# A change to a kernel

A Trainium2 kernel in raw Bass. Each change is traced through the code before it is run; then its result is given, and at the end why.

## The inputs

From the reference program:

~~~python
D_MODEL = 1024
BATCH = 1
SEQ = 2048
DEPTH = 1
CTX_LEN = 256
GRID_W = 64
EXPAND = 2
MIX_WIDTH = EXPAND * D_MODEL
HGRN_WIDTH = MIX_WIDTH // 2
FOURIER_WIDTH = MIX_WIDTH - HGRN_WIDTH
HGRN_HEAD_DIM = 128
HGRN_HEADS = HGRN_WIDTH // HGRN_HEAD_DIM
FOURIER_GROUPS = 4
FOURIER_GROUP_DIM = FOURIER_WIDTH // FOURIER_GROUPS
IN_WIDTH = 5 * HGRN_WIDTH + 2 * FOURIER_WIDTH
CHUNK = 32
POS_BASE = 10000.0
EPS = 1e-6
F_MIN = 1e-6
kernel_name = "hybrid_hgrn2_fnet_prefix"
F32 = jnp.float32
_drawn_inputs = setup_inputs
def setup_inputs(seed: int = 0) -> dict:
    key = jax.random.key(seed)
    ks = jax.random.split(key, 14)
    d = D_MODEL
    nrm = lambda k, s: jax.random.normal(k, s, dtype=F32)
    return {
        "x": nrm(ks[0], (BATCH, SEQ, d)),
        "c": nrm(ks[1], (BATCH, d)),
        "ctx": nrm(ks[2], (BATCH, CTX_LEN, d)),
        "c_ctx": nrm(ks[3], (d,)),
        "norm_w": 1.0 + 0.02 * nrm(ks[4], (DEPTH, d)),
        "w_ada": 0.5 * d ** -0.5 * nrm(ks[5], (DEPTH, d, 3 * d)),
        "b_ada": 0.01 * nrm(ks[6], (DEPTH, 3 * d)),
        "w_in": d ** -0.5 * nrm(ks[7], (DEPTH, d, IN_WIDTH)),
        "lower_bounds": 1.0 + 0.1 * nrm(ks[8], (2, DEPTH, HGRN_WIDTH)),
        "hgrn_norm_w": 1.0 + 0.02 * nrm(ks[9], (DEPTH, HGRN_WIDTH)),
        "w_fourier": FOURIER_GROUP_DIM ** -0.5 * nrm(ks[10], (DEPTH, FOURIER_GROUPS, FOURIER_GROUP_DIM, FOURIER_GROUP_DIM)),
        "b_fourier": 0.01 * nrm(ks[11], (DEPTH, FOURIER_WIDTH)),
        "w_out": MIX_WIDTH ** -0.5 * nrm(ks[12], (DEPTH, MIX_WIDTH, d)),
        "final_norm_w": 1.0 + 0.02 * nrm(ks[13], (d,)),
    }
def setup_inputs(seed=0):
    import zlib
    import numpy as np
    out = dict(_drawn_inputs(seed))
    spreads = {}
    factors = {'ctx': 51.148,
     'c_ctx': 64.0,
     'norm_w': 8.0,
     'b_ada': 8.0,
     'hgrn_norm_w': 27.864,
     'b_fourier': 51.017,
     'final_norm_w': 7.815}
    for name, (base, spread) in spreads.items():
        noise = np.random.default_rng([zlib.crc32(name.encode()), seed]).standard_normal(out[name].shape)
        drawn = base * np.exp(spread * noise) if base else spread * noise
        out[name] = __import__('jax').numpy.asarray(drawn.astype(out[name].dtype))
    for name, factor in factors.items():
        out[name] = (out[name] * factor).astype(out[name].dtype)
    return out
~~~

## The kernel

This version passes the check below. Parts that the changes do not touch are left out, as marked.

~~~python
from contextlib import ExitStack
import concourse.bass as bass
import numpy as np
from concourse import mybir
from concourse.alu_op_type import AluOpType as ALU
F32 = mybir.dt.float32
F32R = mybir.dt.float32r
U8 = mybir.dt.uint8
ACT = mybir.ActivationFunctionType
AX = mybir.AxisListType
P = 128
D = 1024
SEQ = 2048
# ... lines 14 to 16 left out
HEADS = 8
# ... lines 18 to 22 left out
NT = SEQ // P
# ... lines 24 to 75 left out
PIECES = {
# ... lines 77 to 80 left out
    "wave": (COL_U, ACT.Copy, 1.0),
# ... lines 82 to 87 left out
def front(nc, x_rows, ctx_rows, w_ada, w_in, conds, b_ada, b_ada_cols, norm_w_cols, bounds_cols, row_codes, col_code, masks_in,
          ident, masks, one_minus_lb, h_base, h_hi, h_lo, states, value_rows, gate_rows_a, pieces, gate_row):
    H = D // 2
    CT = CTX // P
# ... lines 92 to 110 left out
    TILES = NT + CT
    with Room(nc, "front") as r:
# ... lines 113 to 137 left out
        xs = [*stage0, *stage1, *stage2, *stage0, *stage_c]
# ... lines 139 to 148 left out
        stat = r.sb("stat", [P, TILES, 3])
# ... lines 150 to 157 left out
        x_in = [r.sem(f"x_in{t}", True) for t in range(TILES)]
# ... lines 159 to 161 left out
        (cleared, ident_done, consts_set, silu_done, exp_done, lb_done, row_done, rows_copied, vec_done, vec_added, mod_ready, coded, sq_done, root_done,
         inv_done, normed, turned, modulated, split_hi, split_done) = (r.sem(n, True) for n in (
             "cleared", "ident_done", "consts_set", "silu_done", "exp_done", "lb_done", "row_done", "rows_copied", "vec_done", "vec_added", "mod_ready", "coded",
             "sq_done", "root_done", "inv_done", "normed", "turned", "modulated", "split_hi", "split_done"))
# ... lines 166 to 173 left out
        FUNC = (ACT.Copy, ACT.Silu)
        def turn_of(h):
            return h if h else HEADS
        with nc.Block() as block:
            @block.gpsimd
            def _(pool):
                pool.memset(ident[:], 0.0).then_inc(cleared, 1)
                pool.wait_ge(cleared, 1)
                pool.affine_select(out=ident[:], in_=ident[:], compare_op=ALU.not_equal, fill=1.0, base=0,
                                   pattern=[[-1, P]], channel_multiplier=1).then_inc(ident_done, 1)
            @block.sync
            def _(sp):
                def load_x(t):
                    if t >= NT:
                        at = (t - NT) * P
                        sp.dma_start(xs[t][:], ctx_rows[at:at + P, :]).then_inc(x_in[t], DMA)
                    else:
                        at = t * P
                        sp.dma_start(xs[t][:], x_rows[at:at + P, :]).then_inc(x_in[t], DMA)
                        sp.dma_start(rows[t][:], row_codes[at:at + P, :]).then_inc(x_in[t], DMA)
                def load_mod(i):
                    for half in range(2):
                        ks = slice(half * KT // 2, (half + 1) * KT // 2)
                        sp.dma_start(w_mod[i][:, ks, :], ada_view[:, ks, i * GRP:(i + 1) * GRP]).then_inc(w_mod_in[2 * i + half], DMA)
                def load_block(at, p):
                    wait_count(sp, lo_done, p)
                    sp.dma_start(raw[:], w_view[:, :, at:at + W]).then_inc(w_here, DMA)
                def load_forget(h):
                    wait_count(sp, lo_done, block_c(h))
                    for d, c in enumerate((COL_ZF, COL_ZB)):
                        sp.dma_start(raw[:, :, d * P:(d + 1) * P], w_view[:, :, c + h * P:c + (h + 1) * P]).then_inc(w_here, DMA)
                def load_gate(j):
                    at = 2 * D + j * W
                    sp.wait_ge(lo_done, block_a(j) + 1)
                    sp.dma_start(raw[:], ada_view[:, :, at:at + W]).then_inc(w_here, DMA)
                    wait_count(sp, gate_out, j * DMA)
                    sp.dma_start(gate_part[:], b_ada[0:1, at:at + W]).then_inc(gate_bias_in, DMA)
                def store_gate(j):
                    sp.wait_ge(gate_added, j + 1)
                    sp.dma_start(gate_row[:, j * W:(j + 1) * W], gate_part[:]).then_inc(gate_out, DMA)
                sp.dma_start(cond[:], conds).then_inc(cond_in, DMA)
                load_mod(0)
                load_x(0)
                load_x(1)
                load_mod(1)
                load_x(2)
                load_x(3)
                load_mod(2)
                load_mod(3)
                load_block(COL_I, 0)
                for t in range(4, 8):
                    load_x(t)
                for t in range(8, 12):
                    sp.wait_ge(coded, t - 3)
                    load_x(t)
                for t in range(NT, TILES):
                    load_x(t)
                sp.wait_ge(turned, KT)
                for t in range(12, NT):
                    sp.wait_ge(coded, t - 3)
                    load_x(t)
                for n in range(1, NB):
                    load_block(COL_I + n * W, block_i(n))
                    load_forget(n)
                for n in range(NB):
                    load_block(COL_GA + n * W, block_a(n))
                    load_gate(n)
                    sp.wait_ge(gate_row_done, n + 1)
                    load_forget(NB + n)
                    store_gate(n)
                load_forget(0)
                sp.wait_ge(lo_done, BLOCK_Q)
                sp.dma_start(raw[:, :, 0:P], w_view[:, :, COL_Q:COL_Q + P]).then_inc(w_here, DMA)
                sp.wait_ge(gate_out, NB * DMA)
                sp.wait_ge(masks_in_sem, DMA)
            @block.vector
            def _(v):
                def code(t):
                    v.wait_ge(x_in[t], 2 * DMA)
                    nc.vector.tensor_tensor(xs[t][:, 0:H], xs[t][:, 0:H], rows[t][:], ALU.add)
                    nc.vector.tensor_tensor(xs[t][:, H:D], xs[t][:, H:D], col[:], ALU.add).then_inc(coded, 1)
# ... lines 255 to 262 stand in the diff
                        v.wait_ge(modulated, e + 1)
                        nc.vector.tensor_copy(h_hi[g][:, k, :], tmp[e % TMP][:]).then_inc(split_hi, 1)
                        v.wait_ge(split_hi, e + 1)
                        nc.vector.tensor_tensor(h_lo[g][:, k, :], tmp[e % TMP][:], h_hi[g][:, k, :].bitcast(F32),
                                                ALU.subtract).then_inc(split_done, 1)
                def split_context():
                    v.wait_ge(turned, T_FILLS + KT // 2)
                    for k in range(KT):
                        e = T_FILLS + k
                        v.wait_ge(modulated, e + 1)
                        nc.vector.tensor_copy(hc_hi[:, k, :], tmp[e % TMP][:, 0:CTX]).then_inc(split_hi, 1)
                        v.wait_ge(split_hi, e + 1)
                        nc.vector.tensor_tensor(hc_lo[:, k, :], tmp[e % TMP][:, 0:CTX], hc_hi[:, k, :].bitcast(F32),
                                                ALU.subtract).then_inc(split_done, 1)
                def split_block(p, landed, size=W):
                    b = HOME[p]
                    v.wait_ge(w_here, landed * DMA)
                    nc.vector.tensor_copy(hi[b][:, :, 0:size], raw[:, :, 0:size]).then_inc(hi_done, 1)
                    v.wait_ge(hi_done, p + 1)
                    nc.vector.tensor_tensor(lo[b][:, :, 0:size], raw[:, :, 0:size], hi[b][:, :, 0:size].bitcast(F32),
                                            ALU.subtract).then_inc(lo_done, 1)
                def weigh(h):
                    m = turn_of(h) - 1
                    v.wait_ge(sig_done, m + 1)
                    wait_count(v, key_turned, m)
                    for d in range(2):
                        last = nc.vector.tensor_scalar(key[:, d, :], key[:, d, :], one_minus_lb[:, d, h:h + 1], None, ALU.mult)
                    last.then_inc(key_done, 1)
                    v.wait_ge(key_done, m + 1)
                    nc.vector.tensor_scalar(gate[:], key[:], -1.0, 1.0, ALU.mult, ALU.add).then_inc(gate_raw, 1)
                    v.wait_ge(gate_raw, 2 * m + 1)
                    nc.vector.tensor_scalar(gate[:], gate[:], F_MIN, None, ALU.max).then_inc(gate_raw, 1)
                    v.wait_ge(gate_raw, 2 * m + 2)
                    ones = one[:].to_broadcast([P, CTX])
                    nc.vector.tensor_tensor_scan(gate[:, 0, ::-1], gate[:, 0, ::-1], ones, 1.0, ALU.mult, ALU.mult)
                    nc.vector.tensor_tensor_scan(gate[:, 1, :], gate[:, 1, :], ones, 1.0, ALU.mult, ALU.mult).then_inc(scan_done, 1)
                    v.wait_ge(scan_done, m + 1)
                    nc.vector.tensor_tensor(key[:, 0, 0:CTX - 1], key[:, 0, 0:CTX - 1], gate[:, 0, 1:CTX], ALU.mult)
                    nc.vector.tensor_tensor(key[:, 1, 1:CTX], key[:, 1, 1:CTX], gate[:, 1, 0:CTX - 1], ALU.mult).then_inc(weighed, 1)
                def add_gate_bias(j):
                    v.wait_ge(gate_row_done, j + 1)
                    v.wait_ge(gate_bias_in, (j + 1) * DMA)
                    nc.vector.tensor_tensor(gate_part[:], ps_gate[0:1, 0:W], gate_part[:], ALU.add).then_inc(gate_added, 1)
                nc.vector.memset(eps[:], EPS).then_inc(consts_set, 1)
                nc.vector.memset(one[:], 1.0).then_inc(consts_set, 1)
                v.wait_ge(small_in, 3 * DMA)
                nc.vector.tensor_tensor(lb_exp[:], lb_in[:], lb_in[:], ALU.subtract).then_inc(lb_done, 1)
                v.wait_ge(exp_done, 1)
                nc.vector.reciprocal(lb_inv[:], lb_exp[:]).then_inc(lb_done, 1)
                v.wait_ge(lb_done, 2)
                nc.vector.tensor_tensor(lb[:], lb_exp[:], lb_inv[:], ALU.mult).then_inc(lb_done, 1)
                v.wait_ge(lb_done, 3)
                nc.vector.tensor_tensor(lb_inv[:], lb[:], lb[:], ALU.subtract).then_inc(lb_done, 1)
                v.wait_ge(lb_done, 4)
                nc.vector.tensor_scalar(one_minus_lb[:], lb_inv[:], -1.0, 1.0, ALU.mult, ALU.add).then_inc(lb_done, 1)
                v.wait_ge(lb_done, 5)
                v.wait_ge(consts_set, 2)
                v.wait_ge(col_in, P // GRID_W * DMA)
                code(0)
                for t in range(1, 4):
                    code(t)
                    norm(t - 1)
                norm(3)
                split_block(block_i(0), 1)
                v.wait_ge(vec_done, 4)
                nc.vector.tensor_tensor(vec[:], ps_vec, bias[:].rearrange("p (n o) -> p n o", o=1).to_broadcast([P, 2 * KT, 2]),
                                        ALU.add).then_inc(vec_added, 1)
                v.wait_ge(vec_added, 1)
                nc.vector.tensor_copy(mod_add[:], vec[:, 0:KT, :])
                nc.vector.scalar_tensor_tensor(mod_mul[:], vec[:, KT:2 * KT, :], 1.0,
                                               nw[:].rearrange("p (n o) -> p n o", o=1).to_broadcast([P, KT, 2]),
                                               ALU.add, ALU.mult).then_inc(mod_ready, 1)
                split_rows(0)
                code(4)
                for t in range(5, 8):
                    code(t)
                    norm(t - 1)
                code(8)
                norm(7)
                split_rows(1)
                for t in range(9, 12):
                    code(t)
                    norm(t - 1)
                code(12)
                norm(11)
                split_rows(2)
                for t in range(13, NT):
                    code(t)
                    norm(t - 1)
                norm(NT - 1)
                split_rows(3)
                for t in range(NT, TILES):
                    norm(t)
                split_context()
                v.wait_ge(split_done, E_ALL)
                split_block(block_i(1), 2)
                v.wait_ge(product, fill_of(0, 0, KT) + 1)
                split_block(block_c(1), 4)
                for n in range(1, NB):
                    weigh(n)
                    v.wait_ge(z_done, n)
                    if n + 1 < NB:
                        split_block(block_i(n + 1), 3 * n + 2)
                        v.wait_ge(product, fill_of(0, n, KT) + 1)
                        split_block(block_c(n + 1), 3 * n + 4)
                split_block(block_a(0), 11)
                for n in range(NB):
                    add_gate_bias(n)
                    v.wait_ge(product, fill_of(0, NB - 1, KT) + 1 if n == 0 else fill_of(1, n - 1, KT - 1) + 1)
                    split_block(block_c(NB + n), 14 + 4 * n)
                    weigh(NB + n)
                    v.wait_ge(z_done, NB + n)
                    if n + 1 < NB:
                        split_block(block_a(n + 1), 15 + 4 * n)
                split_block(block_c(0), 28)
                v.wait_ge(product, fill_of(1, NB - 1, KT - 1) + 1)
                split_block(BLOCK_Q, 29, P)
                weigh(0)
            @block.scalar
            def _(act):
                def root(t):
                    if t < NT:
                        act.wait_ge(coded, t + 1)
                    else:
                        act.wait_ge(x_in[t], DMA)
                    wait_count(act, sq_done, t)
# ... lines 389 to 394 stand in the diff
                def modulate_rows(g):
                    for k in range(KT):
                        e = g * KT + k
                        act.wait_ge(turned, e + 1)
                        wait_count(act, split_done, e - TMP + 1)
                        nc.scalar.activation(tmp[e % TMP][:], bank[4 + e % 4][:], ACT.Identity, scale=mod_mul[:, k, 0:1],
                                             bias=mod_add[:, k, 0:1]).then_inc(modulated, 1)
                def modulate_context():
                    for k in range(KT):
                        e, f = T_FILLS + k, T_FILLS + k // 2
                        act.wait_ge(turned, f + 1)
                        act.wait_ge(split_done, e - TMP + 1)
                        at = k % 2 * CTX
                        nc.scalar.activation(tmp[e % TMP][:, 0:CTX], bank[4 + f % 4][:, at:at + CTX], ACT.Identity,
                                             scale=mod_mul[:, k, 1:2], bias=mod_add[:, k, 1:2]).then_inc(modulated, 1)
                def evacuate_rows(kind, n, f):
                    n_fill, n_store = fill_of(kind, n, f), store_of(kind, n, f)
                    o = n_store % 2
                    act.wait_ge(product, n_fill + 1)
                    wait_count(act, stored[o], n_store // 2 * DMA)
                    nc.scalar.activation(out[o][:], bank[n_fill % 4][:].rearrange("p (u w) -> p u w", u=2), FUNC[kind]).then_inc(evacuated, 1)
                    act.wait_ge(evacuated, n_fill + 1)
                    act.dma_start(token_rows[kind][:, 2 * f:2 * f + 2, n * W:(n + 1) * W], out[o][:]).then_inc(stored[o], DMA)
                def evacuate_context_value(n):
                    n_fill = fill_of(0, n, KT)
                    act.wait_ge(product, n_fill + 1)
                    nc.scalar.activation(v_ctx[:, :, n * W:(n + 1) * W], bank[n_fill % 4][:].rearrange("p (u w) -> p u w", u=2),
                                         ACT.Copy).then_inc(evacuated, 1)
                def evacuate_first(name, unit):
                    n_fill, n_store = FIRST_FILL + unit, FIRST_STORE + unit
                    o, group = n_store % 2, unit % NG
                    act.wait_ge(product, n_fill + 1)
                    act.wait_ge(stored[o], n_store // 2 * DMA)
                    flat = out[o][:].rearrange("p u w -> p (u w)")
                    nc.scalar.activation(flat, bank[n_fill % 4][:], PIECES[name][1], scale=PIECES[name][2]).then_inc(evacuated, 1)
                    act.wait_ge(evacuated, n_fill + 1)
                    act.dma_start(pieces[name][0:P, group * GRP:(group + 1) * GRP], flat).then_inc(stored[o], DMA)
                def leave_z(h):
                    m = turn_of(h)
                    act.wait_ge(z_done, m)
                    wait_count(act, key_turned, m - 1)
                    nc.scalar.activation(key[:], ps_z, ACT.Sigmoid, scale=-1.0).then_inc(sig_done, 1)
                def copy_key_t(h):
                    m = turn_of(h)
                    act.wait_ge(key_turned, m)
                    wait_count(act, s_done, m - 1)
                    nc.scalar.activation(key_t[:], ps_kt, ACT.Copy).then_inc(key_t_copied, 1)
                def leave_state(h):
                    m = turn_of(h)
                    act.wait_ge(s_done, m)
                    wait_count(act, s_out, (m - 1) * 2 * DMA)
                    nc.scalar.activation(state[:], ps_s, ACT.Copy).then_inc(s_copied, 1)
                    act.wait_ge(s_copied, m)
                    for d in range(2):
                        act.dma_start(states[d][h * P:(h + 1) * P, :], state[:, d, :]).then_inc(s_out, DMA)
                act.dma_start(bias[:], b_ada_cols[:, 0:2 * KT]).then_inc(small_in, DMA)
                act.dma_start(nw[:], norm_w_cols).then_inc(small_in, DMA)
                act.dma_start(lb_in[:], bounds_cols).then_inc(small_in, DMA)
                for half in range(P // GRID_W):
                    act.dma_start(col[half * GRID_W:(half + 1) * GRID_W, :], col_code).then_inc(col_in, DMA)
                act.dma_start(masks[:], masks_in).then_inc(masks_in_sem, DMA)
                act.wait_ge(cond_in, DMA)
                nc.scalar.activation(silu[:], cond[:], ACT.Silu).then_inc(silu_done, 1)
# ... lines 458 to 480 stand in the diff
                modulate_context()
                for f in range(6, 8):
                    evacuate_rows(0, 0, f)
                evacuate_context_value(0)
                for n in range(1, NB):
                    for f in range(4):
                        evacuate_rows(0, n, f)
                    leave_z(n)
                    for f in range(4, 7):
                        evacuate_rows(0, n, f)
                    copy_key_t(n)
                    evacuate_rows(0, n, 7)
                    leave_state(n)
                    evacuate_context_value(n)
                for n in range(NB):
                    for f in range(4):
                        evacuate_rows(1, n, f)
                    leave_z(NB + n)
                    for f in range(4, 7):
                        evacuate_rows(1, n, f)
                    copy_key_t(NB + n)
                    evacuate_rows(1, n, 7)
                    leave_state(NB + n)
                leave_z(0)
                for unit in range(NG):
                    evacuate_first("key_f", unit)
                copy_key_t(0)
                evacuate_first("key_b", NG)
                leave_state(0)
                for unit in range(NG + 1, 2 * NG):
                    evacuate_first("key_b", unit)
                for unit in range(2 * NG, 3 * NG):
                    evacuate_first("query", unit)
                for o in range(2):
                    act.wait_ge(stored[o], (FIRST_STORE + 3 * NG) // 2 * DMA)
                act.wait_ge(s_out, HEADS * 2 * DMA)
            @block.tensor
            def _(pe):
                def turn_rows(g):
                    for k in range(KT):
                        e = g * KT + k
                        wait_count(pe, modulated, e - 3)
                        for u in range(TPG):
                            t = g * TPG + u
                            if k == 0:
                                pe.wait_ge(normed, t + 1)
                            last = nc.tensor.transpose(bank[4 + e % 4][:, u * P:(u + 1) * P], xs[t][:, k * P:(k + 1) * P], ident[:])
                        last.then_inc(turned, 1)
                def turn_context():
                    pe.wait_ge(normed, TILES)
                    for f in range(KT // 2):
                        pe.wait_ge(modulated, T_FILLS + f - 3)
                        for half in range(2):
                            k = 2 * f + half
                            for u in range(CT):
                                at = half * CTX + u * P
                                last = nc.tensor.transpose(bank[4 + f % 4][:, at:at + P], xs[NT + u][:, k * P:(k + 1) * P], ident[:])
                        last.then_inc(turned, 1)
                def rows_fill(kind, n, f):
                    p = block_i(n) if kind == 0 else block_a(n)
                    b, n_fill = HOME[p], fill_of(kind, n, f)
                    if f == 0:
                        pe.wait_ge(lo_done, p + 1)
                    if kind == 0 and n == 0:
                        pe.wait_ge(split_done, f // 2 * KT + 1 if f < KT else E_ALL)
                    wait_count(pe, evacuated, n_fill - 3)
                    for u in range(2):
                        t = 2 * f + u
                        at = slice(t % TPG * P, (t % TPG + 1) * P) if f < KT else slice(u * P, (u + 1) * P)
                        a_hi, a_lo = (h_hi[t // TPG], h_lo[t // TPG]) if f < KT else (hc_hi, hc_lo)
                        for k in range(KT):
                            if kind == 0 and n == 0 and f < KT and u == 0:
                                pe.wait_ge(split_done, f // 2 * KT + k + 1)
                            last = mm3(nc, bank[n_fill % 4][:, u * W:(u + 1) * W], a_hi[:, k, at], a_lo[:, k, at],
                                       hi[b][:, k, :], lo[b][:, k, :], k == 0, k == KT - 1)
                    last.then_inc(product, 1)
                def context_forget(h):
                    p = block_c(h)
                    b = HOME[p]
                    pe.wait_ge(lo_done, p + 1)
                    wait_count(pe, sig_done, turn_of(h) - 1)
                    for d in range(2):
                        for k in range(KT):
# ... lines 564 to 669 left out
def heads(nc, w_in, one_minus_lb, ident, masks, h_hi, h_lo, states, value_rows, scratch, o_rows):
# ... lines 671 to 677 left out
    with Room(nc, "head") as r:
# ... lines 679 to 742 left out
        with nc.Block() as block:
# ... lines 744 to 876 left out
            def _(act):
                def split_high(h, j):
# ... lines 879 to 881 left out
                    nc.scalar.activation(hi[PIECE_SLOT[j]][:], raw[:], ACT.Copy).then_inc(hi_done, 1)
# ... lines 883 to 886 left out
                def evacuate(h, last, g, slot):
# ... lines 888 to 895 left out
                    nc.scalar.activation(projected[unit % 2][:], ps_proj[unit % 2][:], PIECES[name][1],
                                         scale=PIECES[name][2]).then_inc(proj_copied, 1)
# ... lines 898 to 902 left out
                def step(h, g, last):
# ... lines 904 to 906 left out
                    for d in range(2):
                        act.wait_ge(product[d], after(PROD * n + KEYS_T))
                        nc.scalar.activation(key_t[d][:], ps[d][0][:], ACT.Copy).then_inc(key_t_copied[d], 1)
# ... lines 910 to 912 left out
                    for d in range(2):
                        act.wait_ge(product[d], after(PROD * n + OUT))
                        act.wait_ge(o_stored[d], after(n * DMA))
                        nc.scalar.activation(o[d][:], ps[d][2][:], ACT.Copy).then_inc(o_copied[d], 1)
# ... lines 917 to 933 left out
            def _(v):
# ... lines 935 to 953 left out
                def prepare(h, g, part):
                    n, b = NG * h + g, g % 2
                    for d in range(2):
                        if part == 0:
                            v.wait_ge(loaded[d][b], after((2 * h + g // 2 + 1) * LOADS * DMA))
                            nc.vector.tensor_scalar(key[d][b][:], key[d][b][:], one_minus_lb[:, d, bass.ds(h, 1)], None,
                                                    ALU.mult).then_inc(gated[d], 1)
                        elif part == 1:
                            v.wait_ge(gated[d], after(GATED * n + 1))
                            nc.vector.tensor_scalar(gate[d][:], key[d][b][:], -1.0, 1.0, ALU.mult, ALU.add).then_inc(gated[d], 1)
# ... lines 964 to 966 left out
                        elif part < 3 + MID - 1:
# ... lines 968 to 972 left out
                            nc.vector.tensor_tensor(here, here, nearer, ALU.mult).then_inc(gated[d], 1)
# ... lines 974 to 977 left out
                def first_operands(h, g):
                    n, b = NG * h + g, g % 2
                    for d in range(2):
                        qs, ks, f, inv = (in_blocks(ap[:], d) for ap in (query[d][b], key[d][b], gate[d], inverse[d]))
                        v.wait_ge(gated[d], after(GATED * n + GATED))
                        nc.vector.tensor_tensor(qs[:, :, 0:MID - 1], qs[:, :, 0:MID - 1], inv[:, :, 1:MID], ALU.mult)
                        nc.vector.tensor_tensor(qs[:, :, MID:BASE], qs[:, :, MID:BASE], f[:, :, MID:BASE], ALU.mult)
                        near = in_blocks(first_half[d][:], d)
                        nc.vector.tensor_tensor(near[:, :, 0:MID - 1], ks[:, :, 0:MID - 1], f[:, :, 1:MID], ALU.mult)
                        nc.vector.tensor_copy(near[:, :, MID - 1], ks[:, :, MID - 1])
                        nc.vector.tensor_tensor(ks[:, :, 0:MID - 1], ks[:, :, 0:MID - 1], f[:, :, 1:MID], ALU.mult)
                        nc.vector.tensor_tensor(ks[:, :, MID:BASE], ks[:, :, MID:BASE], inv[:, :, MID:BASE], ALU.mult).then_inc(operand[d], 1)
                def step(h, g, last):
                    n, b = NG * h + g, g % 2
                    ends = last and g == NG - 1
                    for d in range(2):
# ... lines 994 to 996 left out
                        nc.vector.tensor_tensor(qs, qs, f[:, :, 0:1].to_broadcast([P, GRP // BASE, BASE]), ALU.mult)
                        nc.vector.tensor_tensor(ks, ks, f[:, :, BASE - 1:BASE].to_broadcast([P, GRP // BASE, BASE]), ALU.mult
                                                ).then_inc(operand[d], 1)
                        v.wait_ge(copied[d], after(MASKED * n))
                        nc.vector.tensor_tensor(total_of(d, BASE), f[:, :, 0], f[:, :, BASE - 1], ALU.mult).then_inc(totalled[d], 1)
                    for d in range(2):
                        copy_scores(d, 0, 0)
                    for i, size in enumerate(LEVELS):
                        for d in range(2):
# ... lines 1006 to 1011 left out
                            nc.vector.tensor_tensor(qs[:, :, 1, :], qs[:, :, 1, :], tot[:, :, 0, :].to_broadcast(shape), ALU.mult)
                            nc.vector.tensor_tensor(ks[:, :, 0, :], ks[:, :, 0, :], tot[:, :, 1, :].to_broadcast(shape),
                                                    ALU.mult).then_inc(operand[d], 1)
                            v.wait_ge(copied[d], after(MASKED * n + min(i + 1, MASKED - 1)))
                            nc.vector.tensor_tensor(total_of(d, 2 * size), tot[:, :, 0, 0], tot[:, :, 1, 0],
                                                    ALU.mult).then_inc(totalled[d], 1)
# ... lines 1018 to 1035 left out
                    for j in range(TPG):
                        for d in range(2):
# ... lines 1038 to 1042 left out
                            nc.vector.scalar_tensor_tensor(state[d][:, j + 1, :], state[d][:, j, :], total_of(d, P)[:, j:j + 1],
                                                           ps[d][1][:, t, :], ALU.mult, ALU.add).then_inc(chained[d], 1)
# ... lines 1045 to 1076 left out
def tail(nc, ident, tables_in, chan_in, sign_cols_in, sign_row_in, w_fourier, b_cols_in, wave, gate_f, y_f,
# ... lines 1078 to 1084 left out
    with Room(nc, "tail") as r:
# ... lines 1086 to 1123 left out
        stat = r.sb("stat", [P, 3, HEADS])
# ... lines 1125 to 1163 left out
        F_SPLITS = [*((t, 0, F_FIRST) for t in range(3)), *((t, F_FIRST, KT) for t in range(3)), *((t, 0, KT) for t in range(3, NT))]
# ... lines 1165 to 1171 left out
        with nc.Block() as block:
# ... lines 1173 to 1191 left out
            def _(sp):
# ... lines 1193 to 1267 left out
                for t in range(1, NT):
                    if t + 3 < NT:
                        sp.wait_ge(f_used, t + 2 if t > 1 else 2)
                        load_f(t + 6)
                    if t + 2 < NT:
# ... lines 1273 to 1278 left out
            def _(v):
# ... lines 1280 to 1318 left out
                def gate_y(n, c):
# ... lines 1320 to 1323 left out
                    nc.vector.scalar_tensor_tensor(g[c][:], y[:], b_cols[:, m:m + 1], g[c][:], ALU.add, ALU.mult).then_inc(y_gated, 1)
                def split_w_low(j):
# ... lines 1326 to 1329 left out
                    else:
                        nc.vector.scalar_tensor_tensor(w_lo[k][:], w_raw[k][:], hn[:, k:k + 1], w_hi[k][:].bitcast(F32),
                                                       ALU.mult, ALU.subtract).then_inc(w_lo_done, 1)
# ... lines 1333 to 1342 left out
                def reduce_squares(t):
                    v.wait_ge(squared, t + 1)
                    wait_count(v, inverted, t)
                    nc.vector.tensor_reduce(stat[:, 0, :], by_head(work[:]), AX.X, ALU.add).then_inc(reduced, 1)
                def scale_heads(t):
                    oo = o[0][t % 2]
                    v.wait_ge(rooted, t + 1)
                    nc.vector.reciprocal(stat[:, 2, :], stat[:, 1, :]).then_inc(inverted, 1)
                    v.wait_ge(inverted, t + 1)
                    inv = stat[:, 2, :].rearrange("p (h o) -> p h o", o=1).to_broadcast([P, HEADS, P])
                    nc.vector.tensor_tensor(by_head(oo[:]), by_head(oo[:]), inv, ALU.mult).then_inc(scaled, 1)
                    v.wait_ge(scaled, t + 1)
                    nc.vector.tensor_tensor(oo[:], oo[:], ga[t % 2][:], ALU.mult).then_inc(gated, 1)
# ... lines 1356 to 1366 left out
                def add_residual(t):
# ... lines 1368 to 1370 left out
                    for j in range(2):
                        cols = slice(j * H, (j + 1) * H)
                        last = nc.vector.tensor_tensor(tmp[:, cols], ps_o[t % 3][j][:], res_gate[:, cols], ALU.mult)
# ... lines 1374 to 1377 left out
                def finish(t):
# ... lines 1379 to 1382 left out
                    nc.vector.scalar_tensor_tensor(x[b][:], x[b][:], fin[:, 2:3], fnw[:], ALU.mult, ALU.mult).then_inc(finished, 1)
# ... lines 1384 to 1441 left out
                for t in range(NT):
                    if t + 1 < NT:
                        if t == 0:
                            split_f_low(6)
                        elif t + 3 < NT:
# ... lines 1447 to 1450 left out
                    if t + 2 < NT:
                        add_directions(t + 2)
                    finish(t)
                    if t + 2 < NT:
# ... lines 1455 to 1457 left out
            def _(act):
                def split_fold_high(n):
                    act.wait_ge(fold_done, 5 * n + 5)
                    wait_count(act, p_done, 8 * n)
                    nc.scalar.activation(fold_hi[:], u[:], ACT.Copy).then_inc(fold_hi_done, 1)
                def split_table_high(i):
                    a = A_ORDER[i]
                    act.wait_ge(table_here[a], DMA)
                    nc.scalar.activation(tab_hi[a][:], tab_raw[a][:], ACT.Copy).then_inc(table_hi_done, 1)
                def split_cw_high(n):
                    for i in range(2):
                        act.wait_ge(cw_done, 2 * n + i + 1)
                        wait_count(act, p_done, 8 * n)
                        if i == 0:
                            nc.scalar.activation(cw[:], ps_w[0], ACT.Copy).then_inc(cw_copied, 1)
                        nc.scalar.activation(cw_hi[:, i], ps_w[i], ACT.Copy).then_inc(cw_hi_done, 1)
                def split_p_high(n, f):
                    a, t = f // 2, f % 2 * 2
                    act.wait_ge(p_done, 8 * n + f + 1)
                    nc.scalar.activation(p_hi[a][:, t:t + 2, :], ps_p[f % 2], ACT.Copy).then_inc(p_hi_done, 1)
                def copy_sine(n, c, odd):
# ... lines 1479 to 1481 left out
                    nc.scalar.activation(sine[:, odd, :], ps_y[2 + odd][:], ACT.Copy).then_inc(sine_copied, 1)
                def copy_top(n, c):
# ... lines 1484 to 1486 left out
                    nc.scalar.activation(y[:, HALF:HALF + 1], ps_top[:, 0:1], ACT.Copy).then_inc(top_copied, 1)
                def split_w_high(j):
                    k = W_ORDER[j]
                    act.wait_ge(w_here[k], DMA)
                    if k >= KT:
                        nc.scalar.activation(w_hi[k][:], w_raw[k][:], ACT.Copy).then_inc(w_hi_done, 1)
                    else:
                        nc.scalar.activation(w_hi[k][:], w_raw[k][:], ACT.Copy, scale=hn[:, k:k + 1]).then_inc(w_hi_done, 1)
                def split_f_high(n):
# ... lines 1496 to 1498 left out
                    nc.scalar.activation(f_hi[s][:, first:end, :], f_raw[s][:, first:end, :], ACT.Copy).then_inc(f_hi_done, 1)
# ... lines 1500 to 1503 left out
                def root(t):
                    act.wait_ge(reduced, t + 1)
                    nc.scalar.activation(stat[:, 1, :], stat[:, 0, :], ACT.Sqrt, scale=1.0 / P, bias=eps[:, 0:1]).then_inc(rooted, 1)
                def split_heads_high(t):
                    act.wait_ge(turned, t + 1)
                    wait_count(act, a_used, t)
                    for i in range(2):
                        nc.scalar.activation(a_hi[:, i * KT // 2:(i + 1) * KT // 2, :], ps_t[i], ACT.Copy).then_inc(a_hi_done, 1)
                def square_row(t):
# ... lines 1513 to 1515 left out
                    nc.scalar.activation(fin[:, 1:2], fin[:, 0:1], ACT.Sqrt, scale=1.0 / D, bias=eps[:, 0:1]).then_inc(row_rooted, 1)
# ... lines 1517 to 1524 left out
                nc.scalar.activation(sign_cols[:], raw_sign[:], ACT.Copy).then_inc(signs_ready, 1)
                for n in range(FG):
# ... lines 1527 to 1529 left out
                    nc.scalar.activation(mid[0:1, :], ps_w[0][0:1, 0, :], ACT.Copy).then_inc(mid_copied, 1)
# ... lines 1531 to 1567 left out
                root(0)
# ... lines 1569 to 1573 left out
                root(1)
                split_heads_high(0)
                for t in range(NT):
                    if t + 1 < NT:
                        if t == 0:
                            split_f_high(6)
                        elif t + 3 < NT:
# ... lines 1581 to 1583 left out
                    if t + 2 < NT:
                        square(t + 2)
                    store(t)
                    if t + 2 < NT:
                        root(t + 2)
                for b in range(2):
                    act.wait_ge(out_stored[b], NT // 2 * DMA)
            @block.tensor
            def _(pe):
# ... lines 1593 to 1700 left out
                for t in range(NT):
                    a_part(t, 0)
                    if t + 1 < NT:
# ... lines 1704 to 1707 left out
                    elif t + 2 < NT:
# ... lines 1709 to 1768 left out
~~~

## The check

Each version is built for the chip and then run in the instruction-level simulator with its race detector on. The run must end, and the outputs must be finite and agree with the reference within bounds. A version can fail by a data race, a semaphore race, a deadlock, NaN or inf, wrong values, a read of memory that it has not written, or a refusal by the build. The simulator fills memory that was never written with NaN and refuses most reads of bytes that still belong to an earlier tile.

## Change 1, to the kernel above

~~~diff
--- before.py
+++ after.py
@@ -255,8 +255,6 @@
                 def norm(t):
                     v.wait_ge(root_done, t + 1)
                     nc.vector.reciprocal(stat[:, t, 2:3], stat[:, t, 1:2]).then_inc(inv_done, 1)
-                    v.wait_ge(inv_done, t + 1)
-                    nc.vector.tensor_scalar(xs[t][:], xs[t][:], stat[:, t, 2:3], None, ALU.mult).then_inc(normed, 1)
                 def split_rows(g):
                     for k in range(KT):
                         e = g * KT + k
@@ -389,6 +387,9 @@
                     nc.scalar.activation(junk[:], xs[t][:], ACT.Square, accum_out=stat[:, t, 0:1]).then_inc(sq_done, 1)
                     act.wait_ge(sq_done, t + 1)
                     nc.scalar.activation(stat[:, t, 1:2], stat[:, t, 0:1], ACT.Sqrt, scale=1.0 / D, bias=eps[:, 0:1]).then_inc(root_done, 1)
+                def norm(t):
+                    act.wait_ge(inv_done, t + 1)
+                    nc.scalar.activation(xs[t][:], xs[t][:], ACT.Copy, scale=stat[:, t, 2:3]).then_inc(normed, 1)
                 def copy_row(i):
                     act.wait_ge(row_done, i + 1)
                     nc.scalar.activation(rows_sc[i][:], ps_row[i], ACT.Copy).then_inc(rows_copied, 1)
@@ -458,23 +459,36 @@
                 act.wait_ge(lb_done, 1)
                 nc.scalar.activation(lb_exp[:], lb_exp[:], ACT.Exp).then_inc(exp_done, 1)
                 act.wait_ge(consts_set, 2)
-                for t in range(4):
+                root(0)
+                for t in range(1, 4):
                     root(t)
-                    copy_row(t)
+                    norm(t - 1)
+                    copy_row(t - 1)
+                norm(3)
+                copy_row(3)
                 act.wait_ge(mod_ready, 1)
                 modulate_rows(0)
-                for t in range(4, 8):
+                root(4)
+                for t in range(5, 8):
                     root(t)
+                    norm(t - 1)
+                norm(7)
                 for f in range(2):
                     evacuate_rows(0, 0, f)
                 modulate_rows(1)
-                for t in range(8, 12):
+                root(8)
+                for t in range(9, 12):
                     root(t)
+                    norm(t - 1)
+                norm(11)
                 for f in range(2, 4):
                     evacuate_rows(0, 0, f)
                 modulate_rows(2)
-                for t in range(12, TILES):
+                root(12)
+                for t in range(13, TILES):
                     root(t)
+                    norm(t - 1)
+                norm(TILES - 1)
                 for f in range(4, 6):
                     evacuate_rows(0, 0, f)
                 modulate_rows(3)
~~~

### Trace

1. The hunks in order.
   - Hunk 1: the Vector `norm(t)` loses the wait on `inv_done` and the in-place multiply of `xs[t]`. Only the reciprocal stat[:, t, 1] -> stat[:, t, 2] with its `inv_done` increment stays.
   - Hunk 2: the Scalar engine gains `norm(t)`, which waits for `inv_done` at t + 1, writes `xs[t]` in place with `ACT.Copy` and `scale=stat[:, t, 2:3]`, and increments `normed`.
   - Hunk 3: the Scalar program interleaves `root(t)`, `norm(t - 1)` and `copy_row(t - 1)` for tiles 0-3. Tiles 4-7 and 8-11 get the same without the row copies. Tiles 12 to TILES - 1 form one run, ended by `norm(TILES - 1)`, ahead of `evacuate_rows(0, 0, 4)`, `evacuate_rows(0, 0, 5)` and `modulate_rows(3)`.
   - The Vector engine's calls of `norm` are not in the diff and keep their places.

2. Legality of the new operand. Is Copy with a per-partition scale accepted? The Trainium skill's ScalarE page gives ACTIVATE scale and bias as immediates or [128,1] per-partition pointers. The passing code also has `nc.scalar.activation(w_hi[k][:], w_raw[k][:], ACT.Copy, scale=hn[:, k:k + 1])`. `stat[:, t, 2:3]` is such a column, in SBUF, and `xs[t]` is SBUF on both sides with identical ranges. The operand is legal.

3. Data ordering on `xs[t]`. Can the new write overlap a read or write of the tile?
   - `root(t)` reads `xs[t]` with Square into `junk` and increments `sq_done`, then waits `sq_done >= t + 1` before Sqrt increments `root_done`. The Vector reciprocal waits for `root_done` at t + 1 and increments `inv_done`, and the Scalar `norm(t)` waits for `inv_done` at t + 1. Square is therefore complete before the write.
   - For t < 16, `coded` at t + 1 precedes Square, so both additions of `code(t)` are ordered too.
   - The PE reads after `pe.wait_ge(normed, t + 1)`, and only the Scalar engine now increments `normed`, in tile order.
   - Tiles 12-15 lie in `stage0`, like tiles 0-3. SP loads them after `turned >= KT`, which follows `normed` of tiles 0-3.
   
   No unordered pair appears, and each `stat` column has one writer.

4. First group, Scalar against Vector. Scalar: root(0), root(1), norm(0), copy_row(0), root(2), norm(1), copy_row(1), root(3), norm(2), copy_row(2), norm(3), copy_row(3). Vector: code(0), code(1), norm(0), code(2), norm(1), code(3), norm(2), norm(3).
   - root(1) needs `coded` 2, given before the Vector norm(0). norm(0) needs `inv_done` 1, which needs `root_done` 1, already issued. The pattern repeats through norm(3) with `inv_done` 4.
   - Could the PE stand in `turn_rows(0)` waiting for `normed` 4 before it produces the rows that copy_row(0) awaits? The PE's main sequence is left out. However, `turn_rows(0)` at e = 4 waits for `modulated` 1. That needs `mod_ready`, hence `vec_done` 4. A passing PE order therefore has the vector work before that function ends, and it is taken to precede it.
   
   Nothing printed blocks this group.

5. Second and third groups. Scalar: after `modulate_rows(0)`, root(4), root(5), norm(4), through norm(7). Vector: split_rows(0), code(4), code(5), norm(4), code(6), norm(5), code(7), norm(6), code(8), norm(7), split_rows(1). norm(7) needs `inv_done` 8, which the Vector engine gives before split_rows(1); the only step between is code(8), whose load needs `coded` 5.
   Third: root(8) needs `coded` 9, given before split_rows(1). root(9) needs `coded` 10, after split_rows(1), which `modulate_rows(1)` has already fed. norm(11) needs `inv_done` 12, and the Vector engine issues code(12), norm(11) before split_rows(2). Tile 12's load waits for `turned` 8 and `coded` 9, both met by then. Both groups run through.

6. Fourth group, run by hand. CTX_LEN is 256 and P is 128, so CT = 2, NT = 16 and TILES = 18.
   - Scalar, after `modulate_rows(2)`: root(12), root(13), norm(12), root(14), norm(13), root(15), norm(14), root(16), norm(15), root(17), norm(16), norm(17), then evacuate_rows(0, 0, 4) and (0, 0, 5), then `modulate_rows(3)`.
   - Vector, after split_rows(2): code(13), norm(12), code(14), norm(13), code(15), norm(14), then `norm(NT - 1)`, `split_rows(3)`, and only then `for t in range(NT, TILES): norm(t)`, that is norm(16) and norm(17).
   - Through norm(15) the counts match: the Vector engine brings `inv_done` to 16 before split_rows(3), and the Scalar norm(15) needs 16. root(16) and root(17) need only `x_in` at 16 and earlier `sq_done` values, so `root_done` reaches 18.

7. Does `inv_done` reach 17 for the Scalar norm(16)? Its wait is `act.wait_ge(inv_done, t + 1)` with t = 16. The 17th increment is the reciprocal of Vector norm(16), behind `split_rows(3)`. That function at g = 3, k = 0 has e = 24 and waits `v.wait_ge(modulated, e + 1)`, which is 25. Groups 0-2 of `modulate_rows` give 3 x 8 = 24. The 25th comes from `modulate_rows(3)`, which stands after norm(16) in the Scalar program; `modulate_context` comes later still. The Scalar queue is strict FIFO by the Trainium skill's PSUM page, so nothing passes norm(16).
   The cycle is: Scalar norm(16) -> Vector norm(16) -> Vector split_rows(3) -> `modulated` 25 -> Scalar modulate_rows(3) -> Scalar norm(16).

8. Could something outside break the cycle? The printed increments of `modulated` are the two Scalar activations, and the one printed increment of `inv_done` is the Vector reciprocal. The PE cannot supply either. In the version before, the Scalar engine in this stretch only ran `root(t)`, waiting for nothing from Vector norm(16), so modulate_rows(3) could start. The new wait creates the cycle on every schedule.

9. Weighing. The data ordering of the moved multiply is sound, and the first three groups advance. The fourth group should stop with `inv_done` at 16, `modulated` at 24, Scalar and Vector each waiting for the other. No earlier race, illegal operand or unwritten read appears in the printed lines, so the forecast is a hang.

Verdict before the run: it deadlocks (chance of passing: 3 in 100).

### Result

The version deadlocked.

~~~text
DeadlockException: Deadlock detected!
simulate(): machine quiescent with 51 timeline(s) still parked — deadlock:
  core 0 I-173: parked on SemWait { wait: SyncWait { sync_type: semaphore, id: 157, ant_name: Some("front_lo_done"), wait_mode: sem_ge_imm, wait_value: Some(2), wait_reg: None }, receive_overhead_ns: 0 }
  core 0 I-2022: parked on SemWait { wait: SyncWait { sync_type: semaphore, id: 153, ant_name: Some("front_modulated"), wait_mode: sem_ge_imm, wait_value: Some(25), wait_reg: None }, receive_overhead_ns: 29 }
~~~

## Trying a fix

Step 7 found it: `front_modulated` at 25 is the increment only `modulate_rows(3)` gives, held behind Scalar `norm(16)`. The message prints two of 51 parked timelines; `front_lo_done` at 2 is downstream. The repair must put Vector's context reciprocals ahead of `split_rows(3)`, matching Scalar order.

~~~diff
--- before.py
+++ after.py
@@ -349,7 +349,7 @@
                     norm(t - 1)
                 norm(NT - 1)
-                split_rows(3)
                 for t in range(NT, TILES):
                     norm(t)
+                split_rows(3)
                 split_context()
                 v.wait_ge(split_done, E_ALL)
~~~

Vector `norm(16)` and `norm(17)` now need only `root_done` 17 and 18. Scalar reaches those roots with `inv_done` at 15 and 16, and the context loads precede SP's wait on `turned`. `inv_done` then reaches 18, so `modulate_rows(3)` starts and feeds `split_rows(3)`. No count or buffer changes, and every tile keeps its own `stat` columns. The remaining risk is an unprinted PE order or a race hidden behind the hang; success is likely. Chance of passing: 92 in 100.

The patched version passed the check.

The run confirms the cure in the simulator; the patched version was not run on a chip. The patch keeps the whole change: Scalar already held `modulate_rows(3)` behind `norm(17)`, so `split_rows(3)` waits for nothing new. "The repair must put" is too strong: moving Scalar's `norm(16)` and `norm(17)` behind `modulate_rows(3)` would break the cycle too.

## Why change 1 failed

An in-order engine cannot take a wait whose increment stands, on another in-order engine, behind work that needs a later instruction of the first. This follows from the code's semaphore counts and the Trainium skill's strict FIFO for ScalarE and VectorE queues. Before the change, Vector did both the reciprocal and the multiply of the context tiles, so nothing ahead of `modulate_rows(3)` in the Scalar program waited for them; `modulate_context`, which needs them through `turned`, stands after it. A chip would hang too (not run).

The trace in hindsight. The forecast was right. Step 7 decided it, with step 6 supplying the two program orders. Step 4 rested on left-out PE lines: its order, with the vector work before `turn_rows(0)` ends, was inferred from a passing sequence. The failing run settles that doubt, since it got as far as a wait for the 25th `modulated` increment. The Scalar half, `inv_done` 17, comes from the code, not from the printed message. The patched version passed with Scalar's order unchanged, which bears out that the Vector order of the context tiles closed the cycle.

To carry over. When a stage moves to another engine's in-order queue, check for each iteration, especially a tail that the old engine ran after other work, that its new wait is not fed by something queued behind work that needs a later instruction of the new engine.
